# A change to a kernel

A Trainium2 kernel in raw Bass. Each change is traced through the code before it is run; then its result is given, and at the end why.

## The inputs

From the reference program:

~~~python
D_MODEL = 1024
BATCH = 1
SEQ = 256
DEPTH = 1
SB_HEADS = 8
SB_HEAD_DIM = 64
SB_WIDTH = SB_HEADS * SB_HEAD_DIM
SB_BLOCK = 128
POOL_WINDOWS = (2, 4, 8, 16)
POOL_GROUPS = 4
POOL_GROUP_DIM = 64
POOL_WIDTH = POOL_GROUPS * POOL_GROUP_DIM
GM_GROUPS = 4
GM_GROUP_DIM = 64
GM_WIDTH = GM_GROUPS * GM_GROUP_DIM
GM_CHUNK = 128
N_BRANCH = 3
D_FF = 4 * D_MODEL
RMS_EPS = 1e-6
IN_SIZES = (SB_WIDTH, SB_WIDTH, SB_WIDTH, POOL_WIDTH, GM_WIDTH, GM_WIDTH, N_BRANCH * D_MODEL)
D_IN = sum(IN_SIZES)
IN_SPLITS = tuple(int(s) for s in np.cumsum(IN_SIZES)[:-1])
DEPTH_2 = 2
N_MIXERS = 2
N_CONV_LAYERS = (DEPTH_2 + 1) // 2
N_ATTN_LAYERS = DEPTH_2 // 2
N_HEADS = 16
HEAD_DIM = D_MODEL // N_HEADS
MOBA_BLOCK = 256
MOBA_TOP_K = 3
Q_CHUNK = 64
CONV_WIDTH = 31
D_FF_2 = 4 * D_MODEL
N_MOD = 6
EPS = 1e-6
_drawn_inputs = setup_inputs
def setup_inputs(seed=0):
    out = dict(first_inputs(seed))
    for name, value in second_inputs(seed + 1).items():
        if name != "x":
            out[name + "_2"] = value
    return out
def setup_inputs(seed=0):
    import zlib
    import numpy as np
    out = dict(_drawn_inputs(seed))
    spreads = {}
    factors = {'gm_gain': 4.664,
     'b_spatial': 3.01,
     'mix_norm_g_2': 3.805,
     'conv_b_in_2': 8.0,
     'conv_dw_b_2': 8.0,
     'conv_ln_g_2': 4.692,
     'conv_ln_b_2': 8.0,
     'conv_b_out_2': 8.0,
     'attn_q_norm_g_2': 8.0,
     'attn_k_norm_g_2': 8.0}
    for name, (base, spread) in spreads.items():
        noise = np.random.default_rng([zlib.crc32(name.encode()), seed]).standard_normal(out[name].shape)
        drawn = base * np.exp(spread * noise) if base else spread * noise
        out[name] = __import__('jax').numpy.asarray(drawn.astype(out[name].dtype))
    for name, factor in factors.items():
        out[name] = (out[name] * factor).astype(out[name].dtype)
    return out
~~~

## The kernel

This version passes the check below. Parts that the changes do not touch are left out, as marked.

~~~python
from contextlib import ExitStack
import numpy as np
import concourse.bass as bass
from concourse import mybir
ALU = mybir.AluOpType
ACT = mybir.ActivationFunctionType
AX = mybir.AxisListType
F32 = mybir.dt.float32
F32R = mybir.dt.float32r
I32 = mybir.dt.int32
P = 128
SEQ = 256
# ... lines 13 to 20 left out
SB_HEADS = 8
# ... lines 22 to 71 left out
def build_kernel(nc, x, w_in, w_pool, pool_scale, gm_gain, w_spatial, b_spatial, w_br_sb, w_br_pool,
# ... lines 73 to 78 left out
    with ctx:
# ... lines 80 to 86 left out
        def area(name, n):
            start = size[0]
            size[0] += n
            def at(tile, offset, shape, dt=F32):
                assert offset + nbytes(shape) <= n, (name, tile)
                return nc.alloc_sbuf_tensor_at(tile, shape, dt, offset=start + offset)
            return at
        raw = place("raw", [P, RING, UNIT])
        hi = place("hi", [P, RING, UNIT], F32R)
        lo = place("lo", [P, RING, UNIT], F32R)
        X = place("X", [P, TT, D])
        hTh = place("hTh", [P, KT, SEQ], F32R)
        hTl = place("hTl", [P, KT, SEQ], F32R)
        hid_area = area("hid", 16384)
        cst = place("cst", [P, C_END])
        pcol = place("pcol", [P, N_PCOL])
        modT = place("modT", [P, 96])
        cond = place("cond", [P, 16])
        stat = place("stat", [P, 352])
        zero_r = place("zero_r", [P, P], F32R)
        qk_gain = place("qk_gain", [P, 2])
        ada_area = area("ada", 16384)
        row_area = area("rows", 12288)
        acc_area = area("acc", 2048)
        big = area("big", 33600)
        assert size[0] <= nc.sbuf_usable_end
        hidh = hid_area("hidh", 0, [P, 8, SEQ], F32R)
        hidl = hid_area("hidl", 8192, [P, 8, SEQ], F32R)
        ada_raw = ada_area("ada_raw", 0, [P, 2, 4, 512])
        ada_acc = acc_area("ada_acc", 0, [P, 512])
        pool_mean = acc_area("pool_mean", 0, [P, 2, SEQ])
        row_a = row_area("row_a", 0, [P, D])
        row_b = row_area("row_b", 4096, [P, D])
        row_c = row_area("row_c", 8192, [P, D])
        junk_act = big("junk_act", 1024, [P, TT, 2, 512])
        junk_dve = big("junk_dve", 9216, [P, 512])
        row_s = big("row_s", 11264, [P, SEQ])
        y_tmp = big("y_tmp", 12288, [P, D])
        relu = big("relu", 16384, [P, 4 * SEQ])
        sqr = big("sqr", 20480, [P, 4 * SEQ])
        whole = big("whole", 24576, [P, KT, SEQ])
        ada_late = big("ada_late", 24576, [P, 4, 512])
        prow = big("prow", 16384, [P, 2, P])
        dwrow = big("dwrow", 24576, [P, 2, P])
        wsrow = big("wsrow", 18432, [P, 4, P])
        gate = big("gate", 0, [P, 6, TT, 512])
        qT = big("qT", 24576, [P, 4, SEQ])
        kT = big("kT", 28672, [P, 4, SEQ])
        gv_sq = big("gv_sq", 16384, [P, SEQ])
# ... lines 136 to 142 stand in the diff
        pp = row_area("pp", 2048, [P, 2, 16 + SEQ])
        pa = row_area("pa", 4224, [P, 2, 16 + SEQ])
        pb = row_area("pb", 6400, [P, 2, 16 + SEQ])
        gu = row_area("gu", 8576, [P, 2, SEQ])
        bsp = row_area("bsp", 10624, [P, 2, P])
        inv = big("inv", 22528, [P, 2, SEQ])
        u_pad = big("u_pad", 0, [P, 2, 2, U_COLS])
        taps4 = big("taps4", 4608, [P, 3, 2, STRIPS, REP_COLS])
        cmean = big("cmean", 32064, [P, SEQ])
        cacc = hid_area("cacc", 0, [P, KT, SEQ])
        cxc = hid_area("cxc", 8192, [P, KT, SEQ])
        cvar = hid_area("cvar", 14336, [P, SEQ])
        ctmp = hid_area("ctmp", 15360, [P, SEQ])
        csg = row_area("csg", 4096, [P, 2, 2, SEQ])
        cshift = row_area("cshift", 4096, [P, SEQ])
        crstd = row_area("crstd", 5120, [P, SEQ])
        dw_sel = ada_area("dw_sel", 8192, [P, 2, TAP_GROUPS, STRIPS, CH])
        mid_acc = [hid_area("mid_acc0", 8192, [P, 512]), ada_acc]
        Qs = big("Qs", 0, [P, TT, D])
        Ks = big("Ks", 8192, [P, TT, D])
        Vs = big("Vs", 16384, [P, TT, D])
        aS = hid_area("aS", 0, [P, 4, 2, 384])
        aT = big("aT", 24576, [P, 2, 2, 384])
        qT2 = ada_area("qT2", 0, [P, KT, SEQ])
        kT2 = ada_area("kT2", 8192, [P, KT, SEQ])
        ps = ctx.enter_context(nc.psum_tensor("ps", [P, 8, 512], F32))
        ident = cst[:, C_ID:C_ID + P]
        ones = cst[:, C_ONE:C_ONE + P]
        tri = cst[:, C_TRI:C_TRI + P]
        m01 = cst[:, C_M01:C_M01 + P]
        keep = cst[:, C_KEEP:C_KEEP + P]
        neg = cst[:, C_NEG:C_NEG + P]
        dist = cst[:, C_DIST:C_DIST + 3 * P]
        sel = cst[:, C_SEL:C_SEL + CH]
        def par(name, j=0, n=1):
            at = PARAMS[name][0] + j
            return pcol[:, at:at + n]
        def sem(name):
            return ctx.enter_context(nc.semaphore(name))
        raw_landed = [sem(f"raw_landed{i}") for i in range(RING)]
        hi_made = sem("hi_made")
        lo_made = sem("lo_made")
        used = sem("used")
        ada_landed = [sem(f"ada_landed{i}") for i in range(2)]
        mid_landed = sem("mid_landed")
        ada_step = sem("ada_step")
        ada_cols = sem("ada_cols")
        ada_kept = sem("ada_kept")
        x_in = [sem("x_in_0"), sem("x_in_1")]
# ... lines 192 to 195 left out
        first_lo = sem("first_lo")
        zero_ok = sem("zero_ok")
        par_in_pool = sem("par_in_pool")
        par_in = [sem("par_in_first"), sem("par_in_rest")]
        misc_in = sem("misc_in")
        row_a_in = sem("row_a_in")
        row_b_in = sem("row_b_in")
        row_c_in = sem("row_c_in")
        qk_gain_in = sem("qk_gain_in")
        out_sem = sem("out_sem")
        dve_chain = sem("dve_chain")
        act_chain = sem("act_chain")
        pool_chain = sem("pool_chain")
        par_tr = sem("par_tr")
        par_ok = sem("par_ok")
        cond_sig = sem("cond_sig")
        mod_ok = sem("mod_ok")
        x_ver = sem("x_ver")
        x_half = sem("x_half")
        tile0_done = sem("tile0_done")
        ss_act = sem("ss_act")
        x_part = sem("x_part")
        tile1_half = sem("tile1_half")
        last_square = sem("last_square")
        first_sums = sem("first_sums")
        guess_ok = sem("guess_ok")
        rstd_ok = sem("rstd_ok")
        rstd_row = sem("rstd_row")
        whole_made = sem("whole_made")
        tr_done = sem("tr_done")
        hT_hi = sem("hT_hi")
        hT_lo = sem("hT_lo")
        relu_done = sem("relu_done")
        first_relu = sem("first_relu")
        sq_done = sem("sq_done")
        hid_hi = sem("hid_hi")
        hid_lo = sem("hid_lo")
        bias_in = [sem(f"bias_in{i}") for i in range(4)]
        qkv_kept = sem("qkv_kept")
        kT_kept = sem("kT_kept")
        p_kept = sem("p_kept")
        gelu_done = sem("gelu_done")
        gate_kept = sem("gate_kept")
        gate_sig = sem("gate_sig")
        pool_in = sem("pool_in")
        vn_ok = sem("vn_ok")
        mix_done = sem("mix_done")
        z_done = sem("z_done")
# ... lines 244 to 249 stand in the diff
        av_done = sem("av_done")
        o_val = sem("o_val")
        o_hi = sem("o_hi")
        o_lo = sem("o_lo")
        br_tile = sem("br_tile")
        sb_tile = sem("sb_tile")
        pool_gated = sem("pool_gated")
        two_merged = sem("two_merged")
        merged = sem("merged")
        pad_ok = sem("pad_ok")
        glu_sig = sem("glu_sig")
        u_ok = sem("u_ok")
        dw_in = sem("dw_in")
        dw_tr = sem("dw_tr")
        dw_ok = sem("dw_ok")
        taps_landed = [sem(f"taps_landed{i}") for i in range(3)]
        sel_made = sem("sel_made")
        conv_pe = sem("conv_pe")
        conv_kept = sem("conv_kept")
        first_sum = sem("first_sum")
        first_mean = sem("first_mean")
        var_ok = sem("var_ok")
        shift_ok = sem("shift_ok")
        ln_guess = sem("ln_guess")
        cs_sum = sem("cs_sum")
        cs_sq = sem("cs_sq")
        cs_xc = sem("cs_xc")
        cs_ln = sem("cs_ln")
        cs_y = sem("cs_y")
        qk_kept = sem("qk_kept")
        qk_sq = sem("qk_sq")
        qk_ss = sem("qk_ss")
        qk_n = sem("qk_n")
        qk_tr = sem("qk_tr")
        qk_T = sem("qk_T")
        s_z = sem("s_z")
        s_arg = sem("s_arg")
        s_max = sem("s_max")
        s_exp = sem("s_exp")
        s_recip = sem("s_recip")
        s_p = sem("s_p")
        s_tr = sem("s_tr")
        s_pT = sem("s_pT")
        s_o = sem("s_o")
        ss_post = sem("ss_post")
        pool_x = sem("pool_x")
        def split_hi(act, n, slot):
            act.wait_ge(raw_landed[slot], n_landed(n, slot))
            nc.scalar.activation(hi[:, slot], raw[:, slot], ACT.Copy).then_inc(hi_made, 1)
        def n_landed(n, slot):
            return (n - slot) * (16 // RING) + 16
        def split_lo(dve, n, slot, turn=False):
# ... lines 302 to 304 left out
            nc.vector.tensor_tensor(lo[:, slot], raw[:, slot], hi[:, slot].bitcast(F32),
                                    ALU.subtract).then_inc(lo_made, 1)
# ... lines 307 to 323 left out
        def unit_w(pe, u, j, act_h, act_l, k0, bank, first, nk=4):
# ... lines 325 to 328 left out
            for k4 in range(0, nk, 4):
                for ct in range(UNIT // nk // P):
                    o = ps[:, bank + ct // 2, (ct % 2) * SEQ:(ct % 2 + 1) * SEQ]
                    c = slice(ct * P, (ct + 1) * P)
                    for k in range(k4, k4 + 4):
                        mm(pe, o, wh[:, k, c], act_h[:, k0 + k], first and k == 0 and ct % 2 == 0)
                        mm(pe, o, wh[:, k, c], act_l[:, k0 + k])
                        last = mm(pe, o, wl[:, k, c], act_h[:, k0 + k])
            last.then_inc(used, 1)
        def unit_w_by_k(pe, units, k0, banks, fill, nk=4):
# ... lines 339 to 342 left out
            def products(w, act, k, u, bank, start=False):
                wk = w[:, slot_of(u, None)].rearrange("p (k n) -> p k n", k=nk)[:, k]
                for ct in range(tiles):
                    o = ps[:, bank + ct // 2, (ct % 2) * SEQ:(ct % 2 + 1) * SEQ]
                    last = mm(pe, o, wk[:, ct * P:(ct + 1) * P], act[:, k0 + k], start and ct % 2 == 0)
# ... lines 348 to 360 left out
        def unit_x_by_k(pe, u, k0, outs, fill, half_way=lambda: None):
# ... lines 362 to 364 left out
            for k in range(4):
# ... lines 366 to 368 left out
                for tt in range(TT):
                    t = slice(tt * P, (tt + 1) * P)
                    mm(pe, outs(tt), hTh[:, k0 + k, t], wh[:, k], k0 == 0 and k == 0)
                    mm(pe, outs(tt), hTh[:, k0 + k, t], wl[:, k])
                pe.wait_ge(hT_lo, 8 * fill + k0 + k + 1)
                for tt in range(TT):
                    last = mm(pe, outs(tt), hTl[:, k0 + k, tt * P:(tt + 1) * P], wh[:, k])
            last.then_inc(used, 1)
        def mm(pe, o, lhs, rhs, start=False):
            return nc.tensor.matmul(o, lhs, rhs, start=start, stop=False, skip_group_check=True)
        def unit_x(pe, u, j, act_h, act_l, k0, outs, first, nk=4, cols=512, final=False, need=None, tail=None,
# ... lines 380 to 384 left out
            def products(o, tt, n, start, need=None):
                t = slice(tt * P, (tt + 1) * P)
                for k in range(nk):
                    if need is not None:
                        pe.wait_ge(hT_lo, need + k0 + k + 1)
                    mm(pe, o, act_h[:, k0 + k, t], wh[:, k, n], start and k == 0)
                    mm(pe, o, act_l[:, k0 + k, t], wh[:, k, n])
                    last = mm(pe, o, act_h[:, k0 + k, t], wl[:, k, n])
# ... lines 393 to 408 left out
        def unit_by_tile(pe, u, k0):
# ... lines 410 to 413 left out
            for c in range(2):
                n = slice(512 * c, 512 * c + 512)
                for tt in range(TT):
                    o, t = ps[:, 2 * c + tt], slice(tt * P, (tt + 1) * P)
                    for k in range(2):
                        mm(pe, o, hidh[:, k0 + k, t], wh[:, k, n], k == 0)
                        mm(pe, o, hidl[:, k0 + k, t], wh[:, k, n])
                        last = mm(pe, o, hidh[:, k0 + k, t], wl[:, k, n])
                    last.then_inc(br_tile if 2 * c + tt < 3 else used, 1)
        def branch_tile(pe, c, tt):
# ... lines 424 to 428 left out
            for k in range(4):
                mm(pe, o, hidh[:, k, t], wh[:, k], k == 0)
                mm(pe, o, hidl[:, k, t], wh[:, k])
                last = mm(pe, o, hidh[:, k, t], wl[:, k])
# ... lines 433 to 456 left out
        def merged_dve(dve, b, c):
            for k in range(4 * c, 4 * c + 4):
                if k % 2 == 0:
                    dve.wait_ge(hT_hi, 8 * b + k + 2)
                nc.vector.tensor_tensor(hTl[:, k], tr_bank(k), hTh[:, k].bitcast(F32),
                                        ALU.subtract).then_inc(hT_lo, 1)
        def piece(t, k):
            return t[:, k // 4, 512 * (k % 4):512 * (k % 4) + 512]
        def first_hi_act(act, k):
# ... lines 466 to 470 left out
            nc.scalar.activation(piece(hi, k), piece(raw, k), ACT.Copy).then_inc(first_hi if q < 3 else hi_made, 1)
        def first_lo_dve(dve, k):
            u, q = divmod(k, 4)
            dve.wait_ge(*((first_hi, 3 * u + q + 1) if q < 3 else (hi_made, u + 1)))
            nc.vector.tensor_tensor(piece(lo, k), piece(raw, k), piece(hi, k).bitcast(F32),
                                    ALU.subtract).then_inc(first_lo if q < 3 else lo_made, 1)
# ... lines 477 to 479 left out
        def hT_act(act, norm, bias=None):
# ... lines 481 to 483 left out
            for k in range(KT):
# ... lines 485 to 487 left out
                if bias is None:
                    ins = nc.scalar.activation(hTh[:, k], whole[:, k], ACT.Copy)
# ... lines 490 to 496 left out
        def hT_dve(dve, norm, b, scale, bias=None):
# ... lines 498 to 503 left out
            for kk in range(KT):
# ... lines 505 to 511 left out
                if bias is None:
                    ins = nc.vector.tensor_tensor(hTl[:, kk], whole[:, kk], hTh[:, kk].bitcast(F32),
                                                  ALU.subtract)
                else:
                    ins = nc.vector.scalar_tensor_tensor(out=hTl[:, kk], in0=whole[:, kk], scalar=bias(kk),
                                                         in1=hTh[:, kk].bitcast(F32), op0=ALU.add,
                                                         op1=ALU.subtract)
# ... lines 519 to 753 left out
        def gated_dve(dve, which, last, row, scale=None, base=0, between=lambda: None):
# ... lines 755 to 778 left out
        def gate_row(pe, number):
            pe.wait_ge(ada_step, number * 8 + 16)
            pe.wait_ge(ada_kept, event(number) + 1)
            nc.tensor.matmul(ps[:, 7], ones, ada_acc[:], start=True, stop=True).then_inc(ada_cols, 1)
# ... lines 783 to 787 left out
        def late_sum(pe, i):
            if i == 0:
                pe.wait_ge(ada_kept, PAIR + 1)
            for q in range(4):
                last = nc.tensor.matmul(ps[:, 7, 4 * i + q:4 * i + q + 1], ada_late[:, i, q * P:(q + 1) * P],
                                        ones[:, 0:1], start=True, stop=True)
# ... lines 794 to 848 left out
        def mlp_act(act, m):
# ... lines 850 to 853 left out
            def hi_of(par_, chunk):
                act.wait_ge(sq_done, chunk + 1)
                nc.scalar.activation(hid(hidh, par_).rearrange("p k n -> p (k n)"), sqr[:],
                                     ACT.Copy).then_inc(hid_hi, 1)
# ... lines 858 to 906 left out
        def ada_sum(pe, number, acc=None, bank=6, of=None):
# ... lines 908 to 911 left out
            for q in range(4):
                last = nc.tensor.matmul(ps[:, bank, q:q + 1], acc[:, q * P:(q + 1) * P],
                                        ones[:, 0:1], start=True, stop=True)
# ... lines 915 to 940 left out
        def mlp_dve(dve, m):
            u0 = U_MLP[m]
            def lo_of(par_, chunk):
                dve.wait_ge(hid_hi, chunk + 1)
                nc.vector.tensor_tensor(hid(hidl, par_).rearrange("p k n -> p (k n)"), sqr[:],
                                        hid(hidh, par_).rearrange("p k n -> p (k n)").bitcast(F32),
                                        ALU.subtract).then_inc(hid_lo, 1)
# ... lines 948 to 1024 left out
        qsq = big("qsq", 24576, [P, TT, 512])
# ... lines 1026 to 1045 left out
        def conv_lo(dve, k):
            dve.wait_ge(cs_y, k + 1)
            dve.wait_ge(hT_hi, 32 + k + 1)
            nc.vector.tensor_tensor(hTl[:, k], cxc[:, k], hTh[:, k].bitcast(F32),
                                    ALU.subtract).then_inc(hT_lo, 1)
# ... lines 1051 to 1073 left out
        def _(sp):
# ... lines 1075 to 1127 left out
            sp.wait_ge(z_done, SB_HEADS)
# ... lines 1129 to 1180 left out
            store(1, slice(768, D), x_ver, 2 * 5 + 2)
            sp.wait_ge(out_sem, 16 * 5)
        @block.tensor
        def _(pe):
            pe.wait_ge(zero_ok, 1)
            stay_warm(8, 2, zero_r[:].bitcast(F32))
            pe.wait_ge(ident_in, 16)
            def first_parameters():
                parameters_landed(pe)
                nc.tensor.transpose(ps[:, 0, 0:N_MISC], prow[0:N_MISC, 0],
                                    ident[0:N_MISC, 0:N_MISC]).then_inc(par_tr, 1)
            norm_pe(pe, 0, first_parameters)
            def other_parameters():
                pe.wait_ge(par_in[1], 16 * N_PAR_DMAS[1])
                nc.tensor.transpose(ps[:, 7, 0:96], prow[0:96, 1], ident[0:96, 0:96])
                for g in range(4):
                    last = nc.tensor.transpose(ps[:, 6, g * P:(g + 1) * P], wsrow[:, g], ident)
                last.then_inc(par_tr, 1)
            for c, bank in ((0, 0), (1, 2)):
                if c == 0:
                    for h in range(2):
                        unit_w_by_k(pe, [h], 4 * h, [bank], 0)
                    pe.wait_ge(cst_in, 16)
                    other_parameters()
                    continue
                unit_w(pe, 2 * c, None, hTh, hTl, 0, bank, True)
                unit_w(pe, 2 * c + 1, None, hTh, hTl, 4, bank, False)
            for h in range(2):
                unit_x(pe, U_V + h, None, hTh, hTl, 4 * h, lambda tt, c: ps[:, 4 + tt], h == 0)
                if h == 0:
                    ada_sum(pe, 0)
            pe.wait_ge(qkv_kept, 1)
            unit_w(pe, U_PU, None, hTh, hTl, 0, 0, True)
            unit_w(pe, U_PU + 1, None, hTh, hTl, 4, 0, False)
            pe.wait_ge(kT_kept, 1)
            unit_x(pe, U_GV, None, hTh, hTl, 0, lambda tt, c: ps[:, 2, tt * SEQ:(tt + 1) * SEQ],
                   True, nk=8, cols=SEQ)
            ada_sum(pe, 1)
            def both(k):
                return [(2 * k + i, slice(HD * i, HD * i + HD)) for i in range(2)]
            def scores(k):
                if k == 0:
                    pe.wait_ge(qkv_kept, 2)
                else:
                    pe.wait_ge(arg_done, 2 * k)
                for h, r in both(k):
                    nc.tensor.matmul(ps[:, 4 + h % 2, 0:SEQ], kT[r, k, 0:P], qT[r, k, :], start=True,
                                     stop=False, skip_group_check=True)
                for h, r in both(k):
# ... lines 1230 to 1242 stand in the diff
                    pe.wait_ge(o_lo, k)
                at = (k % 2) * SEQ
                for h, r in both(k):
                    mm(pe, ps[r, 7, at:at + SEQ], vS[:, 0, h * HD:h * HD + HD], sbt[:, h % 2, 2, 0:SEQ], True)
                for h, r in both(k):
                    mm(pe, ps[r, 7, at + P:at + SEQ], vS[:, 1, h * HD:h * HD + HD],
                       sbt[:, h % 2, 2, SEQ:384]).then_inc(av_done, 1)
            for s in range(12):
                g = s // 2
                bank = chunk_bank(g)
                if s == 0:
                    pe.wait_ge(p_kept, 1)
                    pe.wait_ge(gelu_done, 1)
                elif s == 2:
                    pe.wait_ge(gelu_done, 2)
                elif s % 2 == 0:
                    pe.wait_ge(gate_kept, g - 1)
                odd_head = s % 2 == 0 and 2 <= s <= SB_HEADS
                unit_x(pe, U_GATE + s, None, hTh, hTl, 4 * (s % 2), lambda tt, c: ps[:, bank + tt],
                       s % 2 == 0, middle=(lambda: suffix(s - 1)) if odd_head else lambda: None)
                if s % 2 and s < SB_HEADS:
                    suffix(s - 1)
                if odd_head:
                    values(s // 2 - 1)
                if s % 2 == 0 and s < SB_HEADS:
                    scores(s // 2)
                if s == 9:
                    pe.wait_ge(pool_in, 1)
                    pe.wait_ge(misc_in, 16 * N_MISC_DMAS)
                    pe.wait_ge(arg_done, SB_HEADS)
                    for i in range(2):
                        last = mm(pe, ps[:, 5, i * SEQ:(i + 1) * SEQ], wpd[:, i], pp[:, i, 16:16 + SEQ], True)
                    last.then_inc(mix_done, 1)
                    pe.wait_ge(vn_ok, 1)
                    for g4 in range(4):
                        r = slice(HD * (g4 % 2), HD * (g4 % 2) + HD)
                        for tt in range(TT):
                            at = (g4 // 2) * SEQ + tt * P
                            last = mm(pe, ps[r, 6, at:at + P], gv[:, tt, g4 * HD:(g4 + 1) * HD],
                                      wsT[:, g4], True)
                    last.then_inc(mix_done, 1)
            pe.wait_ge(o_lo, 6)
            unit_x(pe, U_BR, None, hidh, hidl, 4, lambda tt, c: ps[:, 4 + 2 * c + tt], True, nk=2)
            pe.wait_ge(o_lo, 8)
            pe.wait_ge(gate_kept, 6)
            unit_by_tile(pe, U_BR + 1, 6)
            def merged_transposes(c):
                pe.wait_ge(merged, 2 * c + 2)
                for tt in range(TT):
# ... lines 1292 to 1338 left out
            def conv(c):
                pe.wait_ge(*taps_in(c))
                for kk in range(2):
                    pe.wait_ge(sel_made, 2 * c + kk + 1)
                    for q in range(TAP_GROUPS):
                        for j in range(STRIPS):
                            last = mm(pe, ps[CH * j:CH * j + CH, 4 + c, kk * SEQ:(kk + 1) * SEQ],
                                      dw_sel[:, kk, q, j], taps4[:, c % 3, kk, j, 4 * q:4 * q + SEQ], q == 0)
                    last.then_inc(conv_pe, 1)
            def moments(c):
                for k in (2 * c, 2 * c + 1):
                    pe.wait_ge(cs_xc, k + 1)
                    mm(pe, ps[:, 4, 0:SEQ], ones, cacc[:, k], k == 0)
                for k in (2 * c, 2 * c + 1):
                    pe.wait_ge(cs_sq, k + 1)
                    last = mm(pe, ps[:, 4, SEQ:2 * SEQ], ones, cxc[:, k])
# ... lines 1355 to 1363 left out
            for k in range(2):
                last = mm(pe, ps[:, 4, 0:SEQ], ones, cacc[:, k], k == 0)
# ... lines 1366 to 1392 left out
            def unit_tile(u, tt, k0, o, first, need=None):
# ... lines 1394 to 1397 left out
                for k in range(4):
                    if need is not None:
                        pe.wait_ge(hT_lo, need + k0 + k + 1)
                    mm(pe, o, hTh[:, k0 + k, t], wh[:, k], first and k == 0)
                    mm(pe, o, hTl[:, k0 + k, t], wh[:, k])
                    last = mm(pe, o, hTh[:, k0 + k, t], wl[:, k])
# ... lines 1404 to 1431 left out
            def pair_scores(s):
# ... lines 1433 to 1437 left out
                for i in range(2):
                    b, r = 5 + 2 * i, slice(HD * i, HD * i + HD)
                    mm(pe, ps[:, b, 0:P], qT2[r, s, 0:P], kT2[r, s, 0:P], True)
                    mm(pe, ps[:, b, P:384], qT2[r, s, P:SEQ], kT2[r, s, :]).then_inc(s_z, 1)
# ... lines 1442 to 1450 left out
            def pair_values(k):
# ... lines 1452 to 1457 left out
                for i in range(2):
                    r, v = slice(HD * i, HD * i + HD), slice((2 * k + i) * HD, (2 * k + i + 1) * HD)
                    mm(pe, o[r, 0:SEQ], Vs[:, 0, v], aT[:, k % 2, i, 0:SEQ], True)
                    last = mm(pe, o[r, P:SEQ], Vs[:, 1, v], aT[:, k % 2, i, SEQ:384])
                last.then_inc(s_o, 1)
            filler = {0: (0, 0), 1: (0, 1), 2: (1, 0), 5: (1, 1)}
            for s in range(PAIRS + 3):
                if s in filler:
                    last_values(*filler[s])
                if s < PAIRS:
                    pair_scores(s)
                elif s == PAIRS:
                    pe.wait_ge(hT_lo, 56 + 3)
                    out_tile(0, 0)
                elif s == PAIRS + 1:
                    out_tile(0, 1)
                else:
                    pe.wait_ge(s_arg, AT_HEADS)
                    out_tile(1, 0)
                if 2 <= s < PAIRS + 2:
                    pair_transposes(s - 2)
                if s >= 3:
                    pair_values(s - 3)
            out_tile(1, 1)
            for c in range(2):
                unit_x(pe, U_WO + 2 + c, None, hTh, hTl, 4, lambda tt, _, c=c: y_bank(tt, c, 4), False,
                       need=56 if c == 0 else None, tail=TAIL_BANK[4] if c == 1 else None)
            norm_pe(pe, 5)
            mlp_pe(pe, 2)
        @block.scalar
        def _(act):
            parameters_in(act, PAR_SRC[:5], par_in[0])
            nc.scalar.preload_act_table_set(LN_EXP)
            norm_act(act, 0, None)
            for n in range(2, RING):
                split_hi(act, n, n)
            act.wait_ge(par_ok, 1)
            nc.scalar.activation(cond[:, 8:16], par("c", 0, 8), ACT.Sigmoid).then_inc(cond_sig, 1)
            act_step(act, 0)
            act_step(act, 1)
            nc.scalar.activation(qT[:].rearrange("p k n -> p (k n)"),
                                 pair(0).rearrange("p b n -> p (b n)"), ACT.Copy).then_inc(qkv_kept, 1)
            for u in range(2, 8):
                act_step(act, u)
            act.wait_ge(ada_step, 8 + 8 * 2)
            nc.scalar.activation(vS[:], pair(4), ACT.Copy).then_inc(qkv_kept, 1)
            def gelu(x, dst):
                nc.scalar.activation(dst, x, ACT.Gelu_apprx_tanh).then_inc(gelu_done, 1)
            nc.scalar.preload_act_table_set(GELUS)
            act.wait_ge(pad_ok, 1)
            nc.scalar.activation(pp[:, :, 16:16 + SEQ], ps[:, 0].rearrange("p (k n) -> p k n", k=2),
                                 ACT.Copy).then_inc(p_kept, 1)
            gelu(ps[:, 1], gu[:].rearrange("p k n -> p (k n)"))
# ... lines 1511 to 1516 stand in the diff
                    act.wait_ge(gelu_done, 2)
                else:
                    act.wait_ge(arg_done, h - 1)
                t = sbt[:, h % 2, 0]
                nc.scalar.activation(t, ps[:, 4 + h % 2, 0:384], ACT.Abs, scale=SCALE).then_inc(abs_done, 1)
                act.wait_ge(abs_done, h + 1)
                link_act(act, nc.scalar.activation(t, t, ACT.Exp, scale=-1.0))
                nc.scalar.activation(t, t, ACT.Ln, bias=1.0).then_inc(soft_done, 1)
            def weights(h):
# ... lines 1526 to 1531 stand in the diff
                act.wait_ge(gate_kept, g + 1)
                nc.scalar.activation(gate[:, g], gate[:, g], ACT.Sigmoid).then_inc(gate_sig, 1)
            def gate_from_bank(g, function):
                act.wait_ge(used, U_GATE + 2 * g + 2)
                nc.scalar.activation(gate[:, g], pair(chunk_bank(g)), function).then_inc(gate_kept, 1)
            for s in range(12):
                if s == 10:
                    act.wait_ge(mix_done, 1)
                    for k in range(2):
                        nc.scalar.activation(hidh[:, 4 + k], ps[:, 5, k * SEQ:(k + 1) * SEQ], ACT.Copy,
                                             scale=par("pool_scale", k)).then_inc(o_hi, 1)
                    act.wait_ge(o_val, 1)
                    for k in range(2):
                        nc.scalar.activation(hidh[:, 6 + k], gt[:, 0, k * SEQ:(k + 1) * SEQ],
                                             ACT.Copy).then_inc(o_hi, 1)
                    for g in (2, 3, 0, 1):
                        gate_sigmoid(g)
                if s == 11:
                    gate_from_bank(5, ACT.Sigmoid)
                if s % 2 == 0 and 2 <= s <= SB_HEADS:
                    weights(s - 1)
                act_step(act, U_GATE + s)
# ... lines 1554 to 1563 stand in the diff
                    nc.scalar.preload_act_table_set(SIGMOIDS)
                    gate_from_bank(4, ACT.Sigmoid)
                elif s % 2 and s < 9:
                    gate_from_bank(s // 2, ACT.Copy)
            for u in range(U_BR, U_BR + 3):
                act_step(act, u)
            merged_act(act, 1, 0)
            act_step(act, U_BR + 3)
            merged_act(act, 1, 1)
            for u in range(U_OUT, U_OUT + 2):
                act_step(act, u)
            post_act(act, 0, U_OUT + 3)
            norm_act(act, 1, U_OUT + 4)
            mlp_act(act, 0)
            post_act(act, 1, U_MLP[0] + 31)
            def mod_norm(norm, free, layer, vec):
                norm_act(act, norm, free, lambda k: mod_shift(layer, vec, k), norm - 1)
            mod_norm(2, U_CIN, 0, 0)
            nc.scalar.preload_act_table_set(SIGMOIDS)
            for c in range(4):
                act_step(act, U_CIN + 2 * c)
                act.wait_ge(used, U_CIN + 2 * c + 2)
                for i in range(2):
                    if c >= 2:
                        act.wait_ge(u_ok, 2 * (c - 2) + i + 1)
                    nc.scalar.activation(csg[:, c % 2, i], ps[:, cin_bank(c) + 1, i * SEQ:(i + 1) * SEQ],
                                         ACT.Sigmoid, bias=par("conv_b_in", 8 + 2 * c + i)).then_inc(glu_sig, 1)
                act_step(act, U_CIN + 2 * c + 1)
                if c == 2:
                    act.wait_ge(conv_pe, 2)
                    for k in range(2):
                        nc.scalar.activation(cacc[:, k], ps[:, 4, k * SEQ:(k + 1) * SEQ], ACT.Identity,
                                             bias=par("conv_dw_b", k)).then_inc(conv_kept, 1)
            nc.scalar.preload_act_table_set(LN_EXP)
            act.wait_ge(first_sum, 1)
            nc.scalar.activation(cmean[:], ps[:, 4, 0:SEQ], ACT.Copy, scale=1.0 / SEQ).then_inc(first_mean, 1)
            for k in range(KT):
                act.wait_ge(cs_xc, k + 1)
                nc.scalar.activation(cxc[:, k], cacc[:, k], ACT.Square).then_inc(cs_sq, 1)
            act.wait_ge(cs_sum, 1)
            act.wait_ge(var_ok, 1)
            nc.scalar.activation(ctmp[:], ps[:, 4, 0:SEQ], ACT.Square, scale=1.0 / D).then_inc(shift_ok, 1)
            nc.scalar.activation(cshift[:], ps[:, 4, 0:SEQ], ACT.Copy, scale=1.0 / D).then_inc(shift_ok, 1)
            act.wait_ge(var_ok, 2)
            link_act(act, nc.scalar.activation(crstd[:], cvar[:], ACT.Ln))
            nc.scalar.activation(crstd[:], crstd[:], ACT.Exp, scale=-0.5).then_inc(ln_guess, 1)
            nc.scalar.preload_act_table_set(SILUS)
            for k in range(KT + 1):
                if k < KT:
# ... lines 1613 to 1615 left out
                if k:
                    act.wait_ge(cs_y, k)
                    nc.scalar.activation(hTh[:, k - 1], cxc[:, k - 1], ACT.Copy).then_inc(hT_hi, 1)
# ... lines 1619 to 1630 left out
            def copy_qkv(c):
                dst = (Qs, Ks, Vs)[c // 2]
                nc.scalar.activation(dst[:, :, (c % 2) * 512:(c % 2 + 1) * 512], pair(QKV_BANK[c]),
                                     ACT.Copy).then_inc(qk_kept, 1)
            def keep_T(dst, which):
                for f in range(4):
                    act.wait_ge(qk_tr, 4 * which + f + 1)
                    nc.scalar.activation(dst[:, 2 * f:2 * f + 2].rearrange("p k n -> p (k n)"),
                                         ps[:, QK_BANK[which][f]], ACT.Copy,
# ... lines 1640 to 1658 left out
            for s in range(PAIRS + 3):
                if 2 <= s < PAIRS + 2:
# ... lines 1661 to 1664 left out
                    nc.scalar.activation(aT[:, k % 2], ps[:, 2:4, 0:384], ACT.Copy).then_inc(s_pT, 1)
# ... lines 1666 to 1672 left out
                if s >= 3:
                    k = s - 3
                    act.wait_ge(s_o, k + 1)
                    nc.scalar.activation(hTh[:, k], ps[:, value_bank(k), 0:SEQ], ACT.Copy).then_inc(hT_hi, 1)
# ... lines 1677 to 1683 left out
        def _(dve):
# ... lines 1685 to 1696 left out
            link(dve, nc.vector.tensor_tensor(cond[:, 0:8], cond[:, 8:16], par("c", 0, 8), ALU.mult))
            for u in range(8):
                if u in (2, 3, 5, 6):
                    ada_unit(dve, *((0, 0), (0, 1), (), (1, 0), (1, 1))[u - 2])
                dve_step(dve, u)
                if u == 1:
                    dve.wait_ge(cst_in, 16)
                    dve.wait_ge(par_tr, 2)
                    link(dve, nc.vector.tensor_copy(pcol[:, 128:224], ps[:, 7, 0:96]))
                    k4 = keep.unsqueeze(1).broadcast_to([P, 4, P])
                    nc.vector.tensor_tensor(wsT[:], ps[:, 6].rearrange("p (g n) -> p g n", g=4), k4,
                                            ALU.mult).then_inc(par_ok, 1)
                if u == 4:
                    ada_keep(dve, ADA_IN[0])
                if u == 3:
                    dve.wait_ge(used, 4)
                    nc.vector.tensor_copy(kT[:].rearrange("p k n -> p (k n)"),
                                          pair(2).rearrange("p b n -> p (b n)")).then_inc(kT_kept, 1)
            ada_keep(dve, ADA_IN[1])
            dve_step(dve, 8)
            def gating_norm():
                dve.wait_ge(gelu_done, 2)
                dve.wait_ge(misc_in, 16 * N_MISC_DMAS)
                for tt in range(TT):
                    link(dve, nc.vector.scalar_tensor_tensor(out=gv_sq[:], in0=gv[:, tt], scalar=1.0,
                                                             in1=gv[:, tt], op0=ALU.mult, op1=ALU.mult,
                                                             accum_out=stat[:, tt:tt + 1]))
                rsqrt(dve, N_Y, N_SS, N_V, N_A, SEQ)
                for tt in range(TT):
                    link(dve, nc.vector.scalar_tensor_tensor(out=gv[:, tt], in0=gv[:, tt],
                                                             scalar=stat[:, 8 + tt:9 + tt], in1=gm_row[:],
                                                             op0=ALU.mult, op1=ALU.mult))
                dve_inc(vn_ok)
            def diagonals(t):
                return t.rearrange("p (b n) -> p b n", b=3)[:, 0:3:2, :]
            def log_not(h):
                z = ps[:, 4 + h % 2, 0:384]
                t1, t2, t3 = (sbt[:, h % 2, i] for i in range(3))
                dve.wait_ge(abs_done, h + 1)
                if h >= 2:
                    dve.wait_ge(av_done, h - 1)
                link(dve, nc.vector.tensor_scalar(t2, z, SCALE, 0.0, ALU.mult, ALU.max))
                dve.wait_ge(soft_done, h + 1)
                link(dve, nc.vector.scalar_tensor_tensor(out=t2, in0=t2, scalar=-1.0, in1=t1,
                                                         op0=ALU.mult, op1=ALU.subtract))
                m2 = m01.unsqueeze(1).broadcast_to([P, 2, P])
                n2 = neg.unsqueeze(1).broadcast_to([P, 2, P])
                link(dve, nc.vector.tensor_tensor(diagonals(t2), diagonals(t2), m2, ALU.mult))
                dve_inc(lnot_done)
# ... lines 1746 to 1751 stand in the diff
                nc.vector.tensor_tensor(t3, t3, ps[:, 6, 0:384], ALU.add).then_inc(arg_done, 1)
            for s in range(12):
                if s % 2 == 0 and 2 <= s <= SB_HEADS:
                    argument(s - 1)
                dve_step(dve, U_GATE + s)
                if s % 2 and s < SB_HEADS:
                    argument(s - 1)
                if s % 2 == 0 and s < SB_HEADS:
                    log_not(s)
                    log_not(s + 1)
                if s == 1:
                    gating_norm()
                if s % 2 == 0 and 2 <= s <= SB_HEADS:
                    k = s // 2 - 1
                    dve.wait_ge(o_hi, k + 1)
                    nc.vector.tensor_tensor(hidl[:, k], ps[:, 7, (k % 2) * SEQ:(k % 2 + 1) * SEQ],
                                            hidh[:, k].bitcast(F32), ALU.subtract).then_inc(o_lo, 1)
                if s == 9:
                    dve.wait_ge(mix_done, 2)
                    for i in range(2):
                        o = gt[:, 0, i * SEQ:(i + 1) * SEQ].rearrange("p (t n) -> p t n", t=TT)
                        m = ps[:, 6, i * SEQ:(i + 1) * SEQ].rearrange("p (t n) -> p t n", t=TT)
                        link(dve, nc.vector.tensor_tensor(o, m, bsp[:, i:i + 1].broadcast_to([P, TT, P]),
                                                          ALU.add))
                    nc.vector.tensor_tensor(gt[:, 0], gt[:, 0], gu[:].rearrange("p k n -> p (k n)"),
                                            ALU.mult).then_inc(o_val, 1)
                    for k in range(2):
                        dve.wait_ge(o_hi, 6)
                        nc.vector.scalar_tensor_tensor(out=hidl[:, 4 + k], in0=ps[:, 5, k * SEQ:(k + 1) * SEQ],
                                                       scalar=par("pool_scale", k), in1=hidh[:, 4 + k].bitcast(F32),
                                                       op0=ALU.mult, op1=ALU.subtract).then_inc(o_lo, 1)
                    for k in range(2):
                        dve.wait_ge(o_val, 1)
                        dve.wait_ge(o_hi, 6 + k + 1)
                        nc.vector.tensor_tensor(hidl[:, 6 + k], gt[:, 0, k * SEQ:(k + 1) * SEQ],
                                                hidh[:, 6 + k].bitcast(F32), ALU.subtract).then_inc(o_lo, 1)
            dve.wait_ge(used, U_BR + 1)
            for c in range(2):
                dve.wait_ge(gate_sig, c + 1)
                g = gate[:, 2 + c]
                nc.vector.tensor_tensor(g, g, pair(4 + 2 * c), ALU.mult).then_inc(pool_gated, 1)
            dve.wait_ge(gate_kept, 6)
            for c in range(2):
                for tt in range(TT):
                    dve.wait_ge(*((br_tile, 2 * c + tt + 1) if 2 * c + tt < 3 else (used, U_BR + 2)))
                    g, sum_ = gate[:, 4 + c, tt], gate[:, 2 + c, tt]
                    link(dve, nc.vector.tensor_tensor(g, g, ps[:, 2 * c + tt], ALU.mult))
                    dve.wait_ge(pool_gated, c + 1)
                    nc.vector.tensor_tensor(sum_, sum_, g, ALU.add).then_inc(two_merged, 1)
# ... lines 1801 to 1869 left out
            for k in range(KT):
                if k < 2:
                    nc.vector.tensor_tensor(cacc[:, k], cacc[:, k], cmean[:], ALU.subtract).then_inc(cs_xc, 1)
                else:
                    dve.wait_ge(conv_pe, 2 * (k // 2) + 2)
                    nc.vector.scalar_tensor_tensor(
                        out=cacc[:, k], in0=ps[:, 4 + k // 2, (k % 2) * SEQ:(k % 2 + 1) * SEQ],
                        scalar=par("conv_dw_b", k), in1=cmean[:], op0=ALU.add,
                        op1=ALU.subtract).then_inc(cs_xc, 1)
# ... lines 1879 to 1885 left out
            nc.vector.tensor_tensor(cvar[:], cvar[:], ctmp[:], ALU.subtract).then_inc(var_ok, 1)
            dve.wait_ge(shift_ok, 2)
            for k in range(2):
                nc.vector.tensor_tensor(cacc[:, k], cacc[:, k], cshift[:], ALU.subtract).then_inc(cs_xc, 1)
# ... lines 1890 to 1896 left out
            for k in range(KT + 2):
                if k < KT:
                    if k + 2 < KT:
                        nc.vector.tensor_tensor(cacc[:, k + 2], cacc[:, k + 2], cshift[:],
                                                ALU.subtract).then_inc(cs_xc, 1)
# ... lines 1902 to 1970 left out
            for s in range(PAIRS + 4):
# ... lines 1972 to 1977 left out
                if s >= 4:
                    k = s - 4
                    dve.wait_ge(hT_hi, 56 + k + 1)
                    nc.vector.tensor_tensor(hTl[:, k], ps[:, value_bank(k), 0:SEQ], hTh[:, k].bitcast(F32),
                                            ALU.subtract).then_inc(hT_lo, 1)
# ... lines 1983 to 1994 left out
        def _(pool):
# ... lines 1996 to 2012 left out
            nc.gpsimd.tensor_tensor(pp[:, :, 16:], pool_mean[:], pp[:, :, 16:],
                                    ALU.subtract).then_inc(pool_in, 1)
# ... lines 2015 to 2082 left out
~~~

## The check

Each version is built for the chip and then run in the instruction-level simulator with its race detector on. The run must end, and the outputs must be finite and agree with the reference within bounds. A version can fail by a data race, a semaphore race, a deadlock, NaN or inf, wrong values, a read of memory that it has not written, or a refusal by the build. The simulator fills memory that was never written with NaN and refuses most reads of bytes that still belong to an earlier tile.

## Change 1, to the kernel above

~~~diff
--- before.py
+++ after.py
@@ -136,7 +136,10 @@
         gm_row = big("gm_row", 20480, [P, SEQ])
         vS = ada_area("vS", 0, [P, TT, 512])
         sbt = ada_area("sbt", 4096, [P, 2, 3, 384])
+        sbt_r = ada_area("sbt_r", 4096, [P, 2, 3, 384], F32R)
         gt = ada_area("gt", 4096, [P, 3, 512])
+        tri_r = big("tri_r", 32768, [P, P], F32R)
+        ones_r = row_area("ones_r", 11648, [P, P], F32R)
         gv = ada_area("gv", 13312, [P, TT, SEQ])
         wpd = big("wpd", 21504, [P, 2, P])
         wsT = row_area("wsT", 0, [P, 4, P])
@@ -244,6 +247,9 @@
         abs_done = sem("abs_done")
         soft_done = sem("soft_done")
         lnot_done = sem("lnot_done")
+        hi_kept = sem("hi_kept")
+        lnot_lo = sem("lnot_lo")
+        tri_kept = sem("tri_kept")
         sfx_done = sem("sfx_done")
         arg_done = sem("arg_done")
         a_done = sem("a_done")
@@ -1230,13 +1236,19 @@
                     nc.tensor.matmul(ps[:, 4 + h % 2, SEQ:384], kT[r, k, P:SEQ], qT[r, k, P:SEQ],
                                      start=False, stop=False, skip_group_check=True).then_inc(z_done, 1)
             def suffix(h):
-                pe.wait_ge(lnot_done, h + 1)
+                pe.wait_ge(hi_kept, h + 1)
                 if h >= 1:
                     pe.wait_ge(arg_done, h)
-                t = sbt[:, h % 2, 1]
-                mm(pe, ps[:, 6, 0:SEQ], tri, t[:, 0:SEQ], True)
-                mm(pe, ps[:, 6, P:SEQ], ones, t[:, SEQ:384])
-                mm(pe, ps[:, 6, SEQ:384], tri, t[:, SEQ:384]).then_inc(sfx_done, 1)
+                if h == 0:
+                    pe.wait_ge(tri_kept, 2)
+                for i in range(2):
+                    t = sbt_r[:, h % 2, i]
+                    if i:
+                        pe.wait_ge(lnot_lo, h + 1)
+                    mm(pe, ps[:, 6, 0:SEQ], tri_r[:], t[:, 0:SEQ], i == 0)
+                    mm(pe, ps[:, 6, P:SEQ], ones_r[:], t[:, SEQ:384])
+                    last = mm(pe, ps[:, 6, SEQ:384], tri_r[:], t[:, SEQ:384])
+                last.then_inc(sfx_done, 1)
             def values(k):
                 pe.wait_ge(a_done, 2 * k + 2)
                 if k:
@@ -1511,6 +1523,8 @@
             act_step(act, 8)
             gelu(ps[:, 2], gv[:].rearrange("p t n -> p (t n)"))
             nc.scalar.preload_act_table_set("natural_log_exp_and_others")
+            nc.scalar.activation(tri_r[:], tri, ACT.Copy).then_inc(tri_kept, 1)
+            nc.scalar.activation(ones_r[:], ones, ACT.Copy).then_inc(tri_kept, 1)
             def softplus(h):
                 act.wait_ge(z_done, h + 1)
                 if h < 2:
@@ -1526,6 +1540,9 @@
                 act.wait_ge(arg_done, h + 1)
                 a = sbt[:, h % 2, 2]
                 nc.scalar.activation(a, a, ACT.Exp).then_inc(a_done, 1)
+            def high(h):
+                act.wait_ge(lnot_done, h + 1)
+                nc.scalar.activation(sbt_r[:, h % 2, 0], sbt[:, h % 2, 1], ACT.Copy).then_inc(hi_kept, 1)
             def o_split(k, bank, cols):
                 nc.scalar.activation(hidh[:, k], ps[:, bank, cols], ACT.Copy).then_inc(o_hi, 1)
             def gate_sigmoid(g):
@@ -1554,10 +1571,13 @@
                 if s % 2 == 0 and s < SB_HEADS:
                     softplus(s)
                     softplus(s + 1)
+                    high(s)
                 if s % 2 == 0 and 2 <= s <= SB_HEADS:
                     k = s // 2 - 1
                     act.wait_ge(av_done, 2 * k + 2)
                     o_split(k, 7, slice((k % 2) * SEQ, (k % 2 + 1) * SEQ))
+                if s % 2 == 0 and s < SB_HEADS:
+                    high(s + 1)
                 if s % 2 and s < SB_HEADS:
                     weights(s - 1)
                 if s == 9:
@@ -1746,6 +1766,8 @@
                 link(dve, nc.vector.scalar_tensor_tensor(out=t3, in0=z, scalar=SCALE, in1=t2,
                                                          op0=ALU.mult, op1=ALU.add))
                 link(dve, nc.vector.tensor_tensor(diagonals(t3), diagonals(t3), n2, ALU.add))
+                dve.wait_ge(hi_kept, h + 1)
+                nc.vector.tensor_tensor(sbt_r[:, h % 2, 1], t2, t1, ALU.subtract).then_inc(lnot_lo, 1)
             def argument(h):
                 dve.wait_ge(sfx_done, h + 1)
                 t3 = sbt[:, h % 2, 2]
~~~

### Trace

1. The hunks, in order.
 - Allocations: `sbt_r` is an F32R view of the bytes of `sbt`. `tri_r` is 512 bytes at 32768 in `big`, and `ones_r` is 512 bytes at 11648 in `rows`.
 - Semaphores `hi_kept`, `lnot_lo` and `tri_kept`.
 - PE `suffix(h)`: three fp32 matmuls on bank 6 become six F32R ones (high part, then low part), with new waits.
 - ACT: copies of `tri` and `ones` into `tri_r` and `ones_r` before `softplus`.
 - ACT: new `high(h)`, which copies t2 into the t1 slot.
 - ACT loop: `high(s)` after the two softplus calls, `high(s + 1)` after `o_split`.
 - DVE `log_not(h)`: a trailing wait on `hi_kept` and an in-place subtract into t2.

2. Space. `tri_r` ends at 33280, within 33600. `kT` and `whole` each end at 28672+4096 = 24576+8192 = 32768, so they touch `tri_r` but do not overlap it. `gate` ends at 24576. Only `cmean` (32064 to 33088) overlaps, and ACT writes it in the convolution phase. `ones_r` ends at 12160, within 12288. `bsp` ends at 10624+1024 = 11648, exactly where `ones_r` begins. `row_c` (8192 to 12288) overlaps it. `sbt_r` covers 4096 to 13312, as `sbt` does, and `gv` begins at 13312. No area grows.

3. Could a `row_c` load overwrite `ones_r` too early? Its DMA wait is left out. `row_c` also covers `gu` and `bsp`, which DVE reads at `s == 9`. DVE reaches that after `argument(7)`, which waits `sfx_done` 8, when every read of `ones_r` has finished. A load ordered behind those reads of `gu` and `bsp` is therefore ordered behind `ones_r` as well. The `sp.wait_ge(z_done, SB_HEADS)` line guards a load whose target is not printed; `z_done` 8 is also the release point of `qT` and `kT`, below 32768. No printed line shows a conflict.

4. Are `tri` and `ones` landed when ACT copies them? ACT has no printed wait on `cst_in`. It does run `act.wait_ge(ada_step, 8 + 8 * 2)` before keeping `vS`. DVE waits `cst_in` at u == 1, before its `ada_unit` calls, which start at u == 2. If `ada_step` counts those units, as its name and uses indicate, the constants are ordered before ACT through DVE. PE also waits `cst_in` before units 2 onward, whose `used` counts ACT meets in its steps. `tri_kept` reaches 2 when both copies complete, and `suffix(0)` waits for 2 before its first matmul. Copy is a filler in every table set by the Trainium skill's ScalarE page, so the preceding preload does no harm.

5. Is the t1 slot free for the high part? ACT Ln writes t1 and signals `soft_done`. DVE reads t1 in `t2 = -t2 - t1`, linked, then masks t2, linked, then `dve_inc(lnot_done)`. `high(h)` waits `lnot_done` h+1, so t1's last reader has finished and t2 is final. `argument` uses only t3 and bank 6, so t1 has no later use as a softplus value. The next writer of slot 0 is `softplus(2)`, which waits `arg_done` 1. That follows `sfx_done` 1, so PE has read the high part; PE waited `lnot_lo` 1, so DVE's read has finished too. For `softplus(3)` the count is `arg_done` 2, the same argument for slot 1. At h = 7 it is `arg_done` 6, after head 5 in slot 1. Closed.

6. Is overwriting t2 in place safe? The subtract writes `sbt_r[:, h % 2, 1]`, the bytes of t2. DVE's read of t2 into t3 is inside `link`, and a further link follows. ACT's read of t2 ends before `hi_kept` h+1, which DVE waits for. PE now reads t2's bytes only after `lnot_lo` h+1, while its first three matmuls read slot index 0, guarded by `hi_kept`. The next t2 write in the slot is in `log_not(h+2)`. For h = 0 DVE has by then passed `argument(0)`, thus `sfx_done` 1. The low part is not linked, but it is ordered through PE back to DVE. Same-index input and output give an elementwise in-place operation with no shift.

7. Deadlock, s = 0. PE runs its unit, then `scores(0)`, raising `z_done` to 2. ACT runs `softplus(0)` and `softplus(1)`, neither needing DVE's log work, then `high(0)` waiting `lnot_done` 1. DVE's `log_not(0)` needs `soft_done` 1, raises `lnot_done`, builds t3, then waits `hi_kept` 1. ACT supplies it. DVE's `log_not(1)` follows, `lnot_done` 2 frees `high(1)`, and `hi_kept` 2 frees DVE. PE is not needed in this exchange.

8. Middle trip, s = 2. PE has `suffix(1)` within its unit: `hi_kept` 2 and `lnot_lo` 2 came at s = 0, and `arg_done` 1 from DVE at s = 1. `sfx_done` 2 lets `argument(1)` give `arg_done` 2, then `weights(1)` gives `a_done` 2, `values(0)` gives `av_done` 2, and `scores(1)` gives `z_done` 4. ACT then does `softplus(2)`, `softplus(3)`, `high(2)`, `o_split(0)`, `high(3)`. DVE `log_not(2)` waits `abs_done` 3 and `av_done` 1, both available, then `hi_kept` 3 from `high(2)`. `log_not(3)` waits `hi_kept` 4; ACT's `o_split(0)` in front of `high(3)` waits only `av_done` 2, already reached before `scores(1)`. DVE's `o_hi` wait comes after both log calls. No cycle.

9. Last trips. `high` runs at s = 0, 2, 4, 6 for heads 0 to 7; `suffix` runs for 0, 2, 4, 6 at odd s and 1, 3, 5, 7 at s = 2, 4, 6, 8. Thus `hi_kept` and `lnot_lo` end at 8, matching the waits. Each has a single incrementing engine. At s = 9 `gt[:, 0]` (4096 to 6144) overwrites slot 0's t1 and part of t2, after `mix_done` 2, which follows PE's `arg_done` 8. Closed.

10. Bank 6 accumulation. Only the first matmul at i == 0 sets start, over columns 0 to 255. By the Trainium skill's PSUM page this clears the whole bank's bits on the quadrants written. The `ones_r` product adds on 128 to 255, columns 256 to 383 overwrite at first, and all three ranges add at i == 1. `sfx_done` hangs on the last matmul. The next start waits `arg_done`, so DVE's read has ended.

11. Operands and values. Both sides are F32R, each written through an F32R view by ACT or DVE before PE reads it, the same form as `hi` and `lo`. Inner sizes are 128 and 256, partitions 128. The masks consist of simple constants, by name triangular and ones, so rounding them should cost nothing; their values are set in omitted lines. The high part plus t2 minus high restores the product's precision, and t3 was formed from the full t2 before it was replaced.

12. Weighing. No fault was found. The riskiest new access is the in-place low part over t2, closed by `dve.wait_ge(hi_kept, h + 1)` with PE's `lnot_lo` wait. Residual doubt lies in the unseen `row_c` load and in the `cst_in` order for ACT. The forecast is a pass.

Verdict before the run: it passes the check (chance of passing: 86 in 100).

### Result

The version read memory that it had not written, or went out of bounds.

~~~text
RuntimeError: Attempt to read data for sbuf tensor sbt_87 (id: 44) accessed memory that's potentially conflicting with
  - sbt_r_88 (line 92, 
~~~

## Trying a fix

The message, cut after "line 92,", says that a read through `sbt` touched bytes conflicting with `sbt_r`, the F32R tensor that change 1 lays at the same offset, 4096. Line 92, named beside `sbt_r`, is the allocation in `area`, not the read. In `high(h)`, ACT writes slot 0 through `sbt_r[:, h % 2, 0]`. DVE waits for `hi_kept` h+1, then executes `tensor_tensor(sbt_r[:, h % 2, 1], t2, t1, ALU.subtract)`. Its `t1` is `sbt[:, h % 2, 0]`, so the bytes now belong to `sbt_r`. Order is right, but the tensor is wrong. The repair must read the high part through its writer, bitcast to F32 as `split_lo` does with `hi`. Other printed `sbt` reads follow `sbt` writes, and PE already reads both parts through `sbt_r`.

~~~diff
--- before.py
+++ after.py
@@ -1768,5 +1768,6 @@
                 link(dve, nc.vector.tensor_tensor(diagonals(t3), diagonals(t3), n2, ALU.add))
                 dve.wait_ge(hi_kept, h + 1)
-                nc.vector.tensor_tensor(sbt_r[:, h % 2, 1], t2, t1, ALU.subtract).then_inc(lnot_lo, 1)
+                nc.vector.tensor_tensor(sbt_r[:, h % 2, 1], t2, sbt_r[:, h % 2, 0].bitcast(F32),
+                                        ALU.subtract).then_inc(lnot_lo, 1)
             def argument(h):
                 dve.wait_ge(sfx_done, h + 1)
~~~

The high part is now read through the tensor that wrote it, while `t2` still belongs to `sbt` until this instruction replaces it. Later heads rewrite both slots fully through `sbt` before reading them. Addresses, counts and space totals stay the same. The remaining risks are a second refusal of the in-place write across two tensors, or a fault in the left-out `row_c` load or constant ordering. None shows in printed lines, so a pass is likely. Chance of passing: 87 in 100.

The patched version passed the check.

The run bears out the cause: renaming this one operand was enough to pass. It does not show the effect on a chip, where the patched version was not run. The patch only quiets the check: address, dtype and bytes read are the same as before, and `hi_kept` already ordered the read. It gives up nothing of the change, neither the split nor the shared bytes, and adds no wait.

## Why change 1 failed

The rule that decides is the check's own: most reads, a DVE `tensor_tensor`'s included, are refused when the bytes belong to another tensor than the one named, even at the same address and in the right order. Before the change, the suffix path both wrote and read these bytes as `sbt`; `gt` came over them only afterwards.

Only the checker objects: the Trainium skill's SBUF page describes an operand as a start address with steps and counts, with no tensor name in it. The refused version was not run on a chip.

The trace in hindsight. Step 5 went wrong first: "Is the t1 slot free for the high part?" closed by finding t1's earlier reader finished and then treating DVE's later read as a matter of order only. Step 6 followed the same subtract and checked t2, not t1. Step 11 asked the right kind of question but only for PE: "each written through an F32R view by ACT or DVE before PE reads it". It even used "t2 minus high", so t1 was understood to hold the high part; the name under which DVE read it was never compared with its writer's.

The printed code showed it in `t1, t2, t3 = (sbt[:, h % 2, i] for i in range(3))`, beside the F32R output of `high`. The other added reads of F32R bytes use the writer's name.

Step 12 named the right instruction, the low part over t2, as the riskiest access, but wrongly called it closed on the strength of two waits. It then put the residual doubt in `row_c` and `cst_in`, away from the fault. The patched version left both as they were and passed.

To carry over. When a change lays a second tensor name over existing SBUF bytes, compare for each operand of every later read, non-PE engines included, the name it uses with the name of the last writer; correct semaphores alone do not satisfy this checker.
